# A change to a kernel

A Trainium2 kernel in Tile for eight cores. Each change is traced through the code before it is run; then its result is given, and at the end why.

## The inputs

From the reference program:

~~~python
D_MODEL = 1024
BATCH = 1
SEQ = 256
DEPTH = 1
DEC_BATCH = 1
DEC_SEQ = 4096
PAST_LEN = 512
GRID_W = 64
CHUNK = 128
ROWS_PER_CHUNK = CHUNK // GRID_W
D_MIX = D_MODEL
D_A = D_MIX // 2
D_B = D_MIX - D_A
HEAD_A = 64
H_A = D_A // HEAD_A
H_B = 8
HEAD_B = D_B // H_B
LORA_W = 64
LORA_A = 64
D_IN = 3 * D_A + D_A + 2 * LORA_W + 2 * LORA_A + 3 * D_B
NORM_EPS = 1e-6
GN_EPS = 6.4e-4
DECAY_OFFSET = 0.5
L2_EPS = 1e-12
kernel_name = 'bidir_rwkv7_chunk_gmlp_hybrid_step'
_drawn_inputs = setup_float32
def setup_float32(seed: int = 0) -> dict:
    key = jax.random.key(0)
    ks = jax.random.split(key, 32)
    f32 = jnp.float32
    nrm = lambda k, shape, s: s * jax.random.normal(k, shape, f32)
    st_shape = (DEC_BATCH, DEPTH, H_A, HEAD_A, HEAD_A)
    return {
        'x_prompt': nrm(ks[0], (BATCH, SEQ, D_MODEL), 1.0),
        'x_sample': nrm(ks[1], (DEC_BATCH, DEC_SEQ, D_MODEL), 1.0),
        'c': nrm(ks[2], (DEC_BATCH, D_MODEL), 1.0),
        'state_fwd': nrm(ks[3], st_shape, 1.0),
        'state_bwd': nrm(ks[4], st_shape, 1.0),
        'c_ctx': nrm(ks[5], (D_MODEL,), 1.0),
        'ln_pre': 1.0 + nrm(ks[6], (DEPTH, D_MODEL), 0.05),
        'ln_post': 1.0 + nrm(ks[7], (DEPTH, D_MODEL), 0.05),
        'w_mod': nrm(ks[8], (DEPTH, D_MODEL, 3 * D_MODEL), 0.5 * D_MODEL ** -0.5),
        'b_mod': nrm(ks[9], (DEPTH, 3 * D_MODEL), 0.02),
        'w_in': nrm(ks[10], (DEPTH, D_MODEL, D_IN), D_MODEL ** -0.5),
        'ts_mu': 0.25 + nrm(ks[11], (DEPTH, 2, 3 * D_A), 0.1),
        'w0': nrm(ks[12], (DEPTH, 2, D_A), 0.5),
        'w_up': nrm(ks[13], (DEPTH, 2, LORA_W, D_A), 0.5 * LORA_W ** -0.5),
        'a0': nrm(ks[14], (DEPTH, 2, D_A), 0.2),
        'a_up': nrm(ks[15], (DEPTH, 2, LORA_A, D_A), 0.5 * LORA_A ** -0.5),
        'k_k': 0.85 + nrm(ks[16], (DEPTH, 2, D_A), 0.05),
        'k_a': 1.0 + nrm(ks[17], (DEPTH, 2, D_A), 0.05),
        'r_k': nrm(ks[18], (DEPTH, 2, H_A, HEAD_A), 0.1),
        'gn_w': 1.0 + nrm(ks[19], (DEPTH, D_A), 0.05),
        'gn_b': nrm(ks[20], (DEPTH, D_A), 0.02),
        'sgu_ln_g': 1.0 + nrm(ks[21], (DEPTH, D_B), 0.05),
        'sgu_ln_b': nrm(ks[22], (DEPTH, D_B), 0.02),
        'w_s': nrm(ks[23], (DEPTH, H_B, CHUNK, CHUNK), CHUNK ** -0.5),
        'b_s': 1.0 + nrm(ks[24], (DEPTH, H_B, CHUNK), 0.1),
        'w_out': nrm(ks[25], (DEPTH, D_MIX, D_MODEL), D_MIX ** -0.5),
    }
def setup_float32(seed=0):
    import zlib
    import numpy as np
    out = dict(_drawn_inputs(seed))
    spreads = {}
    factors = {'state_fwd': 8.0,
     'state_bwd': 8.0,
     'ln_post': 3.847,
     'gn_w': 7.265,
     'gn_b': 40.31,
     'sgu_ln_g': 6.514,
     'sgu_ln_b': 36.21,
     'b_s': 3.208,
     'r_k': 3.412}
    for name, (base, spread) in spreads.items():
        noise = np.random.default_rng([zlib.crc32(name.encode()), seed]).standard_normal(out[name].shape)
        drawn = base * np.exp(spread * noise) if base else spread * noise
        out[name] = __import__('jax').numpy.asarray(drawn.astype(out[name].dtype))
    for name, factor in factors.items():
        out[name] = (out[name] * factor).astype(out[name].dtype)
    return out
def setup_inputs():
    return {k: jnp.asarray(v).astype(jnp.bfloat16) for k, v in setup_float32(0).items()}
~~~

## The kernel

This version passes the check below. Parts that the changes do not touch are left out, as marked.

~~~python
import math
import numpy as np
import ml_dtypes
import concourse.bass as bass
import concourse.tile as tile
from concourse import mybir
from concourse.kernels.custom_comms.mesh import tile_mesh_allgather_device, tile_mesh_alltoall_device
from concourse.libnrt import PhysicalAddress, get_dma_mask_from_physical, logical_to_physical_core_id
BF = mybir.dt.bfloat16
F32 = mybir.dt.float32
ACT = mybir.ActivationFunctionType
ALU = mybir.AluOpType
EG = [list(range(8))]
L = 546
PO = 514
NC = 9
CK = 64
CDEC = math.exp(-0.5)
def input_shard_spec():
    m = ("core_a", "core_b", "hbm")
    return {"w_mod": (None, None, m), "b_mod": (None, m)}
def _consts():
    P = np.arange(128)
# ... lines 24 to 27 left out
    def add(name, a):
        nonlocal off
        a = np.asarray(a, np.float32).reshape(128, -1)
        cols[name] = (off, a.shape[1])
        arrs.append(a)
        off += a.shape[1]
# ... lines 34 to 41 left out
    def vari(a, b):
        return [a, b, np.where(top, a, b)]
    def dbl(a):
        return np.concatenate([a, a], 1)
    def kinds(v):
        a, b = [(-gt, -lt), (ge, le)], [(-lt, -gt), (ge, le)]
        return np.concatenate([vari(*p)[v] for k in (a, b) for p in k], 1)
# ... lines 49 to 53 left out
    tt = np.arange(544)
# ... lines 55 to 77 left out
def _flags():
    f = np.ones((8, 5), np.float32)
    f[:, 4] = 1 - np.arange(8) % 2
    f[0, 0] = 0
    f[7, 1] = 0
    f[0, 2] = 0
    f[7, 3] = 0
    return f.astype(ml_dtypes.bfloat16)
def kernel(tc, ins, outs):
    nc = tc.nc
    PE, V, S, G = nc.tensor, nc.vector, nc.scalar, nc.gpsimd
    load = {"a": 0.0, "v": 0.0}
    def ncols(ap):
        n = 1
        for s in ap.shape[1:]:
            n *= s
        return n
    def evac(out, in_, eng=None):
        n = ncols(in_)
        ca, cv = 190 + 0.83 * n, 70 + 1.04 * n
        if eng is None:
            eng = "a" if load["a"] + ca <= load["v"] + cv else "v"
        if eng == "a":
            load["a"] += ca
            return S.copy(out, in_)
        load["v"] += cv
        return V.tensor_copy(out, in_)
    def act(out, in_, func, **kw):
        load["a"] += 200 + 0.83 * ncols(in_)
        return S.activation(out, in_, func, **kw)
    def tt(out, a, b, op=ALU.mult, eng=None, psum=False):
        if eng is G:
            return G.tensor_tensor(out, a, b, op=op)
        load["v"] += 70 + (1.04 if psum else 0.55) * ncols(out)
        return V.tensor_tensor(out, a, b, op=op)
    def mm(out, lhsT, rhs, start=True, stop=True):
        return PE.matmul(out, lhsT, rhs, start=start, stop=stop, skip_group_check=True)
    SYNC = mybir.DependencyInfo(mybir.DependencyClass.Sync, mybir.DependencyReason.DATA)
    xs, xp = ins["x_sample"], ins["x_prompt"]
    w_in, w_out = ins["w_in"], ins["w_out"]
    out_p, out_s, out_f, out_b = outs
    pid = nc.partition_id()
# ... lines 120 to 126 left out
    pst = ExitStack()
    PS = {"p": pst.enter_context(tc.psum_pool(name="ps", bufs=1)), "n": 3}
    def mmt(name="mm"):
        return PS["p"].tile([128, 1024], F32, tag="mm", bufs=PS["n"], name=name)
    def bgt(name="bg"):
        return PS["p"].tile([128, 512], F32, tag="bg", bufs=2, name=name)
    cst = pers.tile([128, carr.shape[1]], BF, name="cst")
    idt = pers.tile([128, 128], BF, name="idt")
    nc.sync.dma_start(idt[:], idtab[:, :])
    def C(name):
        o, n = ccol[name]
        return cst[:, o:o + n]
    idn = idt[:]
    i64 = C("i64")
    flg = pers.tile([128, 5], BF, name="flg")
    epsn = pers.tile([128, 5], F32, name="epsn")
# ... lines 143 to 148 left out
    gmp = gms.enter_context(tc.sbuf_pool(name="gmp", bufs=1))
    p1 = ExitStack()
    wp = p1.enter_context(tc.sbuf_pool(name="wp", bufs=1))
    hT = gmp.tile([128, 8, 548], BF, name="hT")
    eps_ = ExitStack()
    ep = eps_.enter_context(tc.sbuf_pool(name="ep", bufs=1))
    prm = pers.tile([128, 128], F32, name="prm")
    R = {}
    nrow = [0, 0]
    def ldgroup(tile_, eng, items):
        n0 = nrow[1]
        for name, ap, n in items:
            R[name] = nrow[1]
            eng.dma_start(tile_[nrow[1] - n0:nrow[1] - n0 + n, :], ap)
            nrow[1] += n
        return n0, nrow[1] - n0
    def ldfin(tile_, n0, n):
        pps = mmt("pps")
        ppsb = pps[:].bitcast(BF)
        PE.transpose(ppsb[:, 0:n], tile_[0:n, :], idn[0:n, 0:n])
        V.tensor_copy(prm[:, n0:n0 + n], ppsb[:, 0:n])
    def pr(name, i, n=1):
        return prm[:, R[name] + i:R[name] + i + n]
    prow = ep.tile([128, 128], BF, name="prow")
# ... lines 173 to 176 left out
    wm = ep.tile([128, 8, 384], BF, name="wm")
    nc.sync.dma_start(wm[:], ins["w_mod"][0].rearrange("(k p) n -> p k n", p=128))
    ldfin(prow, *g0)
    thc = ep.tile([128, 16], F32, name="thc")
    S.activation(thc[:], pr("c", 0, 16), ACT.Tanh, scale=0.5)
    sc = ep.tile([128, 8, 2], BF, name="sc")
    V.scalar_tensor_tensor(sc[:].rearrange("p k w -> p w k"), thc[:].rearrange("p (w k) -> p w k", w=2), 1.0,
                           pr("c", 0, 16).rearrange("p (w k) -> p w k", w=2), op0=ALU.add, op1=ALU.mult)
    xt = [ep.tile([128, 1024], BF, name="xt%d" % i) for i in range(5)]
# ... lines 186 to 196 left out
    mmine = pers.tile([128, 6], F32, name="mmine")
    for j in range(3):
        V.tensor_scalar(mmine[:, 2 * j:2 * j + 2], mps[:, 2 * j:2 * j + 2], 0.5, pr("bmod", j), op0=ALU.mult, op1=ALU.add)
    mall = pers.tile([128, 8, 6], F32, name="mall")
    tile_mesh_allgather_device(tc, mall[:], mmine[:], "R p f -> S p R f", replica_groups=EG)
    prow2 = ep.tile([128, 128], BF, name="prow2")
# ... lines 203 to 218 left out
    shift = pers.tile([128, 2, 8], F32, name="shift")
    got_mod = V.tensor_copy(shift[:], mv[:, :, 0:8])
    asc = pers.tile([128, 2, 8], F32, name="asc")
    V.scalar_tensor_tensor(asc[:], mv[:, :, 8:16], 1.0, pr("lnpre", 0, 8).unsqueeze(1).to_broadcast([128, 2, 8]),
                           op0=ALU.add, op1=ALU.mult)
    gp = pers.tile([128, 2, 8], F32, name="gp")
    tt(gp[:], mv[:, :, 16:24], pr("lnpost", 0, 8).unsqueeze(1).to_broadcast([128, 2, 8]))
    ssq = ep.tile([128, 8], F32, name="ssq")
    G.memset(ssq[:], 1.0)
    rsx = ep.tile([128, 8], F32, name="rsx")
    xn = []
    for i in range(5):
        n = 128 if i < 4 else 36
        junk = ep.tile([128, 1024], BF, tag="junk", bufs=2, name="junk")
# ... lines 233 to 238 left out
    for i in range(5):
        n = 128 if i < 4 else 36
        t = ep.tile([128, 1024], BF, tag="xn%d" % i, name="xn")
# ... lines 242 to 247 left out
    tmpe = ep.tile([128, 8, 36], F32, name="tmpe")
    for w_, a, b, dst in ((1, 0, 34, hT[:, :, 514:548]), (0, 34, 36, hT[:, :, 0:514:513])):
# ... lines 250 to 267 left out
    def wload(name, c0, n):
        t = gmp.tile([128, 8, 512], BF, tag="win", bufs=3, name="win")
        for q in range(2):
            dm = nc.sync.dma_start(t[:, 4 * q:4 * q + 4, 0:n], w_in[0, 512 * q:512 * q + 512, c0:c0 + n].rearrange("(k p) n -> p k n", p=128))
            if name != "k":
                tc.add_manual_dep(dm.ins, got_mod.ins.name, SYNC, reason="modulation exchange first")
        wpieces[name] = t
    def proj(wfn):
        pt = mmt("pj")
        for k in range(8):
            mm(pt[:, 0:512], wfn(k), hT[:, k, 0:512], start=(k == 0), stop=(k == 7))
            mm(pt[:, 512:548], wfn(k), hT[:, k, 512:548], start=(k == 0), stop=(k == 7))
        return pt
    def c1(name, j):
        return lambda k: wpieces[name][:, k, 128 * j:128 * j + 128]
    mu = [[None] * 12 for _ in range(3)]
    muc = wp.tile([128, 3, 12], F32, name="muc")
# ... lines 285 to 291 left out
    rT = rkvp.tile([128, 4, L], BF, name="rT")
    kT = rkvp.tile([128, 4, L], BF, name="kT")
    vT = pers.tile([128, 4, L], BF, name="vT")
    def shifted(dst, base, j, name, bg):
        i = base + j
        for h in range(2 if bg else 1):
            o, n = (273 * h, 273) if bg else (0, L)
            if bg:
                pt = bgt("pj")
                for k in range(8):
                    mm(pt[:, 0:275], wpieces[name][:, k, 128 * j:128 * j + 128], hT[:, k, o:o + 275], start=(k == 0), stop=(k == 7))
            else:
                pt = proj(c1(name, j))
            t = wp.tile([128, L], F32, tag="pre", bufs=2, name="pre")
            act(t[:, 0:n], pt[:, 1:n + 1], ACT.Identity, scale=muc[:, 2, i:i + 1])
            load["v"] += 2 * (70 + 1.04 * n)
            V.scalar_tensor_tensor(t[:, 0:n], pt[:, 0:n], muc[:, 0, i:i + 1], t[:, 0:n], op0=ALU.mult, op1=ALU.add)
            V.scalar_tensor_tensor(dst[:, j, o:o + n], pt[:, 2:n + 2], muc[:, 1, i:i + 1], t[:, 0:n], op0=ALU.mult, op1=ALU.add)
# ... lines 310 to 313 left out
    dm = nc.sync.dma_start(cst[:], ctab[:, :])
    tc.add_manual_dep(dm.ins, got_mod.ins.name, SYNC, reason="modulation exchange first")
    for j in range(4):
        shifted(kT, 4, j, "k", False)
    wup = wp.tile([128, 2, 512], BF, name="wup")
    aup = wp.tile([128, 2, 512], BF, name="aup")
    w0r = wp.tile([128, 2, 512], BF, name="w0r")
# ... lines 321 to 326 left out
    pt = proj(c1("lo", 0))
    twd = wp.tile([128, L], BF, name="twd")
    act(twd[:], pt[:, 1:547], ACT.Tanh)
    pt = proj(c1("lo", 1))
    adT = wp.tile([128, L], BF, name="adT")
    evac(adT[:], pt[:, 1:547])
    tok = [(128 * i, 128) for i in range(4)] + [(PO, 32)]
# ... lines 334 to 337 left out
    dps = ExitStack()
    dp = dps.enter_context(tc.sbuf_pool(name="dp", bufs=1))
    sqk = dp.tile([128, 4, L], BF, tag="tha", name="sqk")
    tt(sqk[:], kT[:], kT[:])
    kkp = wp.tile([128, 8], F32, name="kkp")
    V.tensor_tensor(kkp[:], pr("kk", 0, 8), pr("kk", 0, 8), op=ALU.mult)
    k2s = wp.tile([128, 8, 16], BF, name="k2s")
    tt(k2s[:], C("selk").rearrange("p (a b) -> p a b", a=8), kkp[:].unsqueeze(2).to_broadcast([128, 8, 16]))
    kkrow = wp.tile([16, 1024], BF, tag="kkrow", name="kkrow")
    nc.scalar.dma_start(kkrow[:], ins["k_k"].rearrange("o d n -> o (d n)").to_broadcast([16, 1024]))
    sTk = wp.tile([16, 1024], BF, name="sTk")
    tt(sTk[:], C("selkT")[0:16, :], kkrow[:])
    pt = mmt("ss")
# ... lines 351 to 353 left out
    rs16b = wp.tile([16, L], BF, name="rs16b")
    load["v"] += 700
    rs16 = wp.tile([16, L], F32, tag="kkrow", name="rs16")
# ... lines 357 to 359 left out
    KR = pers.tile([128, 2, 4, 2, 576], BF, name="KR")
    BK = pers.tile([128, 2, 4, 2, 576], BF, name="BK")
    for t in (KR, BK):
        G.memset(t[:, :, :, :, 544:576], 0.0)
    GC = pers.tile([128, 2, 4, NC], F32, name="GC")
    rkd = rkvp.tile([128, 2, 4, L], BF, name="rkd")
    kac = wp.tile([128, 2, 8], F32, name="kac")
    V.tensor_scalar(kac[:, 0, :], pr("ka", 0, 8), 0.5, None, op0=ALU.mult)
    V.tensor_scalar(kac[:, 1, :], pr("ka", 0, 8), -0.5, 1.0, op0=ALU.mult, op1=ALU.add)
    a0h = wp.tile([128, 8], F32, name="a0h")
    V.tensor_scalar(a0h[:], pr("a0", 0, 8), 0.5, None, op0=ALU.mult)
    def s16(ap):
        return ap.rearrange("p j (c t) -> p j c t", t=64)
    for d in range(2):
        tha = dp.tile([128, 4, L], BF, tag="tha", name="tha")
        fk = dp.tile([128, 4, L], BF, tag="fk", name="fk")
        kk = dp.tile([128, 4, L], BF, tag="kk", name="kk")
        E = dp.tile([128, 4, NC, 65], BF, tag="E", name="E")
        ei = dp.tile([128, 4, 544], BF, tag="ei", name="ei")
        th = dp.tile([128, 5, 512], BF, tag="th", name="th")
        for i, (t0, n) in enumerate(tok):
            pt = mmt("lw")
            mm(pt[0:n, 0:512], twd[:, t0:t0 + n], wup[:, d, :], start=True, stop=False)
# ... lines 383 to 414 left out
        V.tensor_copy(GC[:, d, :, 8], E[:, :, 8, 32 * (1 - d)])
        tt(fk[:], fk[:], kT[:])
        tt(rkd[:, d], rT[:], fk[:], eng=G)
        V.tensor_scalar(tha[:], tha[:], 0.5, 0.5, op0=ALU.mult, op1=ALU.add)
        tt(tha[:], tha[:], kk[:])
        ie, xe = 1 - d, d
        for (src, o, dsta, dstb) in (
            (kk, xe, KR[:, d, :, 0, 0:512], KR[:, d, :, 0, 512:544]),
            (rT, ie, KR[:, d, :, 1, 0:512], KR[:, d, :, 1, 512:544]),
        ):
            en = G if src is rT else None
            tt(s16(dsta), s16(src[:, :, 0:512]), E[:, :, 0:8, o:o + 64], eng=en)
            tt(dstb, src[:, :, PO:PO + 32], E[:, :, 8, o:o + 32], eng=en)
        for a, src in ((0, tha), (1, fk)):
            tt(BK[:, d, :, a, 0:512], src[:, :, 0:512], ei[:, :, 0:512])
            tt(BK[:, d, :, a, 512:544], src[:, :, PO:PO + 32], ei[:, :, 512:544])
    dps.close()
    mixT = pers.tile([128, 8, L], BF, name="mixT")
    rkb = wp.tile([128, 8, 128], BF, name="rkb")
    tt(rkb[:], C("blk").unsqueeze(1).to_broadcast([128, 8, 128]), pr("rk", 0, 8).unsqueeze(2).to_broadcast([128, 8, 128]))
    sza = pers.tile([128, 4, L], BF, name="sza")
    bon = pers.tile([128, 4, L], BF, name="bon")
    for m in range(4):
        pt = mmt("bo")
        for d in range(2):
            lh = rkb[:, 4 * d + m, :]
            mm(pt[:, 0:512], lh, rkd[:, d, m, 0:512], start=(d == 0), stop=(d == 1))
            mm(pt[:, 512:L], lh, rkd[:, d, m, 512:L], start=(d == 0), stop=(d == 1))
        tt(bon[:, m, :], vT[:, m, :], pt[:, 0:L], psum=True)
    wst = gmp.tile([128, 8, 128], BF, tag="vn", name="wst")
    wsTs = gmp.tile([128, 8, 128], BF, name="wsTs")
    nc.scalar.dma_start(wst[:], ins["w_s"][0].rearrange("g p q -> p g q"))
    pt = mmt("wt")
    ptb = pt[:].bitcast(BF)
    for g in range(8):
        PE.transpose(ptb[:, 128 * g:128 * g + 128], wst[:, g, :], idn)
    V.tensor_copy(wsTs[:].rearrange("p g n -> p (g n)"), ptb[:, 0:1024])
    wsp = gmp.tile([32, 8, 128], BF, tag="vn", name="wsp")
    nc.scalar.dma_start(wsp[:], ins["w_s"][0, :, bass.ds((pid * 32) % 128, 32), :].rearrange("g p q -> p g q"))
    wsTp = gmp.tile([128, 8, 32], BF, name="wsTp")
    pt = mmt("wt2")
    ptb = pt[:].bitcast(BF)
    for g in range(8):
        PE.transpose(ptb[:, 32 * g:32 * g + 32], wsp[:, g, :], idn[0:32, 0:32])
    V.tensor_copy(wsTp[:].rearrange("p g n -> p (g n)"), ptb[:, 0:256])
    bsr = gmp.tile([128, 8, 128], BF, name="bsr")
    bsp = gmp.tile([128, 8, 32], BF, name="bsp")
    G.memset(bsr[:], 0.0)
    G.memset(bsp[:], 0.0)
    nc.scalar.dma_start(bsr[0:1], ins["b_s"][:, :, :])
    nc.scalar.dma_start(bsp[0:1], ins["b_s"][:, :, bass.ds((pid * 32) % 128, 32)])
    lnb = gmp.tile([128, 512], BF, name="lnb")
    nc.scalar.dma_start(lnb[:], ins["sgu_ln_b"][:, :].to_broadcast([128, 512]))
    Cs = gmp.tile([128, 4, 128], BF, name="Cs")
    Cp = gmp.tile([128, 4, 32], BF, name="Cp")
    pt = mmt("cs2")
    for g in range(8):
        ct, f = g // 2, g % 2
        o = pt[64 * f:64 * f + 64, 128 * ct:128 * ct + 128]
        mm(o, lnb[:, 64 * g:64 * g + 64], wsTs[:, g, :], start=True, stop=False)
        mm(o, C("ones")[:, 0:64], bsr[:, g, :], start=False, stop=True)
        o = pt[64 * f:64 * f + 64, 512 + 32 * ct:512 + 32 * ct + 32]
        mm(o, lnb[:, 64 * g:64 * g + 64], wsTp[:, g, :], start=True, stop=False)
        mm(o, C("ones")[:, 0:64], bsp[:, g, :], start=False, stop=True)
    V.tensor_copy(Cs[:].rearrange("p a b -> p (a b)"), pt[:, 0:512])
    V.tensor_copy(Cp[:].rearrange("p a b -> p (a b)"), pt[:, 512:640])
    vn = gmp.tile([128, 5, 512], BF, tag="vn", name="vn")
    def vbtile(i):
        t0, n = (1 + 128 * i, 128) if i < 4 else (515, 32)
        pt = bgt("vb")
        for k in range(8):
            mm(pt[0:n, :], hT[:, k, t0:t0 + n], wpieces["vb"][:, k, :], start=(k == 0), stop=(k == 7))
        st6 = gmp.tile([128, 6], F32, tag="st6", bufs=2, name="st6")
        mvs = gmp.tile([128, 2], F32, tag="mvs", bufs=2, name="mvs")
        vrs = gmp.tile([128, 1], F32, tag="vrs", bufs=2, name="vrs")
        load["v"] += 1500
        V.bn_stats(st6[0:n], pt[0:n, :])
        V.bn_aggr(mvs[0:n], st6[0:n])
        V.tensor_scalar(vrs[0:n], mvs[0:n, 1:2], 1e-6, None, op0=ALU.add)
        G.tensor_tensor(vrs[0:n], vrs[0:n], epsn[0:n, 1:2], op=ALU.pow)
        V.tensor_scalar(vn[0:n, i, :], pt[0:n, :], mvs[0:n, 0:1], vrs[0:n], op0=ALU.subtract, op1=ALU.mult)
    vbtile(4)
    vmine = nc.dram_tensor("vmine", [32, 512], BF)
    vall = nc.dram_tensor("vall", [8, 32, 512], BF)
    nc.sync.dma_start(vmine[:, :], vn[0:32, 4, :])
    tile_mesh_allgather_device(tc, vall[:, :, :], vmine[:, :], replica_groups=EG)
    vnp = gmp.tile([128, 512], BF, name="vnp")
# ... lines 502 to 504 left out
    def background():
        def bproj(name, j, h):
            pt = bgt()
            for k in range(8):
                mm(pt[:, 0:273], wpieces[name][:, k, 128 * j:128 * j + 128], hT[:, k, 1 + 273 * h:274 + 273 * h], start=(k == 0), stop=(k == 7))
            return pt[:, 0:273]
        def silu2(dst, pt):
            t = gmp.tile([128, 273], BF, tag="tz", bufs=2, name="tz")
            act(t[:], pt, ACT.Tanh, scale=0.5)
            load["v"] += 400
            V.scalar_tensor_tensor(dst, t[:], 1.0, pt, op0=ALU.add, op1=ALU.mult)
        for i in range(4):
            vbtile(i)
        hs = [slice(0, 273), slice(273, L)]
        for m in range(4):
            for h in range(2):
                silu2(sza[:, m, hs[h]], bproj("za", m, h))
            load["v"] += 700
            V.scalar_tensor_tensor(bon[:, m, :], bon[:, m, :], pr("gnb", m), sza[:, m, :], op0=ALU.add, op1=ALU.mult)
        for ct in range(4):
            uz = gmp.tile([128, L], BF, tag="uz", bufs=2, name="uz")
            for h in range(2):
                silu2(uz[:, hs[h]], bproj("zb", ct, h))
            for h in range(2):
                tt(uz[:, hs[h]], uz[:, hs[h]], bproj("u", ct, h), psum=True)
            pt = bgt("gm")
            pt2 = bgt("gm2")
            for f in range(2):
                g = 2 * ct + f
                for i in range(4):
                    mm(pt[64 * f:64 * f + 64, 128 * i:128 * i + 128], vn[:, i, 64 * g:64 * g + 64], wsTs[:, g, :])
                mm(pt2[64 * f:64 * f + 64, 0:32], vnp[:, 64 * g:64 * g + 64], wsTp[:, g, :])
            sg = gmp.tile([128, 544], BF, tag="sg", bufs=2, name="sg")
            load["v"] += 800
            V.scalar_tensor_tensor(sg[:, 0:512].rearrange("p (i n) -> p i n", i=4), pt[:, 0:512].rearrange("p (i n) -> p i n", i=4),
                                   pr("lng", ct), Cs[:, ct, :].unsqueeze(1).to_broadcast([128, 4, 128]), op0=ALU.mult, op1=ALU.add)
            V.scalar_tensor_tensor(sg[:, 512:544], pt2[:, 0:32], pr("lng", ct), Cp[:, ct, :], op0=ALU.mult, op1=ALU.add)
            tt(mixT[:, 4 + ct, 0:512], sg[:, 0:512], uz[:, 0:512])
            tt(mixT[:, 4 + ct, PO:PO + 32], sg[:, 512:544], uz[:, PO:PO + 32])
    yrs = ExitStack()
    yrp = yrs.enter_context(tc.sbuf_pool(name="yrp", bufs=1))
    YR = yrp.tile([128, 2, 8, 544], BF, name="YR")
    GSm = yrp.tile([128, 2, 2, 4, 128], BF, name="GSm")
    stk = yrp.tile([128, 2, 2, 8, 64], BF, name="stk")
    G.tensor_copy(stk[0:64].rearrange("p d a h n -> p (d a h) n"), idn[0:64, 0:64].unsqueeze(1).to_broadcast([64, 32, 64]))
    gps = ExitStack()
    gp_ = gps.enter_context(tc.sbuf_pool(name="gp_", bufs=1))
    mPP = C("mP").rearrange("p (v h k n) -> p v h k n", v=3, h=2, k=2)
    load["a"] = load["v"] = 0.0
    mK = C("mK").rearrange("p (v s n) -> p v s n", v=3, s=2)
    def gt(shape, tag, bufs=2):
        return gp_.tile(shape, BF, tag=tag, bufs=bufs, name=tag)
    SP0 = gt([128, 2, 4, 128], "sp0", 1)
    V.memset(SP0[:], 0.0)
    P0s = [gt([128, 2, 2, 2, 128], "p0b%d" % i, 1) for i in range(2)]
    RBs = [gt([128, 2, 2, 2, 128], "rbb%d" % i, 1) for i in range(2)]
    for i in range(2):
        V.memset(P0s[i][:], 0.0)
        (V, G, G)[i].memset(RBs[i][:], 0.0)
    for hh in range(2):
        V.tensor_copy(SP0[64 * hh:64 * hh + 64, :, :, 64:128].rearrange("p a b n -> p (a b) n"),
                      idn[64 * hh:64 * hh + 64, 64 * hh:64 * hh + 64].unsqueeze(1).to_broadcast([64, 8, 64]))
    H2 = [slice(0, 64), slice(64, 128)]
    vA = {}
    def vtok(i):
# ... lines 570 to 572 left out
        pt = mmt("tv")
        if i < 4:
            for j in range(4):
                mm(pt[:, 128 * j:128 * j + 128], vT[:, j, 128 * i:128 * i + 128], idn)
            evac(t[:].rearrange("p j e n -> p (j e n)"), pt[:, 0:512])
        else:
            V.memset(t[:], 0.0)
            for s in range(2):
                for j in range(4):
                    mm(pt[64 * s:64 * s + 32, 128 * j:128 * j + 128], vT[:, j, PO:PO + 32], idn)
                evac(t[64 * s:64 * s + 32].rearrange("p j e n -> p (j e n)"), pt[64 * s:64 * s + 32, 0:512])
        vA[i] = t
    state = [SP0[:, 0], SP0[:, 1]]
    def hgroup(tile_i, dd, P0, Rb):
        prompt = tile_i == 4
        ds = [0, 1] if prompt else [dd, dd]
# ... lines 589 to 591 left out
        FJ = [(f, jj) for jj in range(2) for f in range(2)]
# ... lines 593 to 609 left out
        def level(src, lev, e):
            X_, T_, XT_ = src
# ... lines 612 to 614 left out
            def go(p, h, out, lhsT, rhs):
                mm(out, lhsT, rhs, start=(p, h) not in first, stop=True)
                first.add((p, h))
            for h in range(2):
                o = H2[h]
                for u in range(2):
                    for p in range(2):
                        P = H2[p]
# ... lines 623 to 630 left out
                for p in range(2):
                    P = H2[p]
# ... lines 633 to 696 left out
        gb = gt([128, 2, 2, 2, 128], "gb")
# ... lines 698 to 712 left out
        for hh in range(2):
# ... lines 714 to 717 left out
        for hh in range(2):
# ... lines 719 to 744 left out
        H = gt([128, 2, 4, 64], "H")
# ... lines 746 to 766 left out
        py = mmt("y")
# ... lines 768 to 790 left out
        for g_ in list(live):
# ... lines 792 to 798 left out
    late = lps.enter_context(tc.sbuf_pool(name="late", bufs=1))
    GSx = late.tile([128, 4, 2, 2, 128], BF, name="GSx")
    V.tensor_copy(GSx[:, :, :, :, 0:64].rearrange("p j a d n -> p (a d) j n"), GSm[:, :, :, :, 0:64].rearrange("p a d j n -> p (a d) j n"))
    pt = mmt("pst")
# ... lines 803 to 809 left out
    for hh in range(2):
        r = slice(64 * hh, 64 * hh + 64)
        evac(GSx[r, :, :, :, 64:128].rearrange("p j a d n -> p (a d) j n"), pb[r, hh].rearrange("p a d j n -> p (a d) j n"), eng="av"[hh])
    hb = late.tile([128, 8, 4, 64], BF, name="hb")
    V.memset(hb[:], 0.0)
    GAb = late.tile([128, 8, 2, 128], BF, name="GAb")
    V.memset(GAb[:], 0.0)
    s0 = late.tile([64, 2, 2, 64], BF, name="s0")
    for d, nm in ((0, "state_fwd"), (1, "state_bwd")):
        nc.scalar.dma_start(s0[:, d], ins[nm][0, 0, bass.ds((pid // 2) * 2, 2)].rearrange("h v k -> v h k"))
    pt = mmt("s0")
# ... lines 821 to 825 left out
    xpp = xps.enter_context(tc.sbuf_pool(name="xpp", bufs=1))
    GA = xpp.tile([128, 8, 256], BF, name="GA")
    tile_mesh_alltoall_device(tc, GA[:], GSx[:].rearrange("p j a d n -> p (j a) (d n)"), replica_groups=EG)
    gav = GA[:].rearrange("p r (d n) -> p r d n", d=2)
    for hh in range(2):
        r = slice(64 * hh, 64 * hh + 64)
        (V.tensor_copy if hh else S.copy)(GAb[r, :, :, r], gav[r, :, :, 64:128])
    for i in range(8):
# ... lines 834 to 839 left out
    RX = xpp.tile([128, 8, 256], BF, name="RX")
    tile_mesh_alltoall_device(tc, RX[:], hb[:].rearrange("p r q n -> p r (q n)"), replica_groups=EG)
    rxv = RX[:].rearrange("p s (q n) -> p s q n", q=4)
    gnr = late.tile([128, 512], BF, name="gnr")
    nc.scalar.dma_start(gnr[:], ins["gn_w"][:, :].to_broadcast([128, 512]))
    xrs = []
    for i, (t0, n) in enumerate(tok):
        xr = late.tile([128, 1024], BF, name="xr%d" % i)
        nc.sync.dma_start(xr[0:n, :], xs[0, bass.ds(pid * 512 + t0, n), :] if i < 4 else xp[0, bass.ds(pid * 32, 32), :])
        xrs.append(xr)
    background()
    wo = []
    for h in range(2):
        t = gmp.tile([128, 8, 512], BF, tag="win", bufs=3, name="wo")
        nc.sync.dma_start(t[:], w_out[0, :, 512 * h:512 * h + 512].rearrange("(k p) n -> p k n", p=128))
        wo.append(t)
    gbc = late.tile([128, 2, 1024], BF, name="gbc")
    for w_ in range(2):
        pt = mmt("gb")
        for k in range(8):
            dgt = late.tile([128, 128], BF, tag="dgt", bufs=2, name="dgt")
            G.tensor_scalar(dgt[:], idn, gp[:, w_, k:k + 1], 0.0, op0=ALU.mult, op1=ALU.add)
            mm(pt[:, 128 * k:128 * k + 128], C("ones"), dgt[:])
        evac(gbc[:, w_], pt[:])
    sqd = late.tile([128, 1], F32, name="sqd")
    S.activation(sqd[:], epsn[:, 0:1], ACT.Sqrt)
    pst.close()
    pst = ExitStack()
    PS["p"], PS["n"] = pst.enter_context(tc.psum_pool(name="ps3", bufs=1)), 4
    for e in range(2):
# ... lines 870 to 872 left out
    def finish(t0, n, prompt):
        def pm(t):
            return t[:, 0:4 * n].rearrange("p (m n) -> p m n", m=4)
        bb = slice(t0, t0 + n)
        rb_ = slice(512, 544) if prompt else bb
        a = int(prompt)
        py_ = mmt("y0")
        for m in range(4):
            for d in range(2):
                for e in range(2):
                    mm(py_[64 * e:64 * e + 64, n * m:n * m + n], stk[:, d, a, 2 * m + e, :], YR[:, d, 2 * m + e, rb_],
                       start=(m == 0 and d == 0), stop=(d == 1))
        y = xpp.tile([128, 4, 128], BF, tag="y", bufs=2, name="y")
        S.copy(y[:, :, 0:n], pm(py_))
        pc_ = mmt("yc")
        mm(pc_[:, 0:4 * n].rearrange("p (m n) -> p m n", m=4), C("cen"), y[:, :, 0:n])
        sq = xpp.tile([128, 4, 128], BF, tag="sq", bufs=2, name="sq")
        S.activation(sq[:, :, 0:n], pm(pc_), ACT.Square)
        ysz = xpp.tile([128, 4, 128], BF, tag="ysz", bufs=2, name="ysz")
        tt(ysz[:, :, 0:n], pm(pc_), sza[:, :, bb], psum=True)
        for m in range(4):
            mm(pc_[0:n, 512:520], sq[:, m, 0:n], C("selg").rearrange("p (m n) -> p m n", m=4)[:, m, :], start=(m == 0), stop=(m == 3))
        r8 = xpp.tile([128, 8], F32, tag="r8", bufs=2, name="r8")
        S.activation(r8[0:n], pc_[0:n, 512:520], ACT.Sqrt, bias=epsn[0:n, 2:3])
        V.reciprocal(r8[0:n], r8[0:n])
        rx_ = xpp.tile([128, 512], BF, tag="rx", bufs=2, name="rx")
        tt(rx_[0:n].rearrange("p (h c) -> p h c", h=8), gnr[0:n].rearrange("p (h c) -> p h c", h=8),
           r8[0:n].unsqueeze(2).to_broadcast([n, 8, 64]))
        pr_ = mmt("rb")
        for m in range(4):
            mm(pr_[:, n * m:n * m + n], rx_[0:n, 128 * m:128 * m + 128], idn[0:n, 0:n], start=(m == 0), stop=True)
        tt(ysz[:, :, 0:n], ysz[:, :, 0:n], pm(pr_), psum=True)
        tt(mixT[:, 0:4, bb], ysz[:, :, 0:n], bon[:, :, bb], op=ALU.add)
    land = [nc.dram_tensor("land%d" % i, [8, n, 1024], BF) for i, (t0, n) in enumerate(tok)]
    ots = []
    for i, (t0, n) in enumerate(tok):
        w_ = 0 if i < 4 else 1
        if i == 0:
            finish(*tok[0], False)
        if i < 4:
            finish(*tok[i + 1], i == 3)
        pt = mmt("op")
        for kt in range(8):
            for hh in range(2):
                mm(pt[0:n, 512 * hh:512 * hh + 512], mixT[:, kt, t0:t0 + n], wo[hh][:, kt, :], start=(kt == 0), stop=(kt == 7))
        xr = xrs[i]
        junk = xpp.tile([128, 1024], BF, tag="junk", bufs=1, name="junk")
        rr = xpp.tile([128, 1], F32, tag="rr", bufs=2, name="rr")
        S.activation(junk[0:n], pt[0:n, :], ACT.Square, accum_out=rr[0:n])
        S.activation(rr[0:n], rr[0:n], ACT.Sqrt, scale=1.0 / 1024, bias=epsn[0:n, 4:5])
        V.reciprocal(rr[0:n], rr[0:n])
        ot = xpp.tile([128, 1024], BF, tag="ot%d" % i, name="ot")
        V.scalar_tensor_tensor(ot[0:n], pt[0:n, :], rr[0:n], gbc[0:n, w_], op0=ALU.mult, op1=ALU.mult)
        tt(ot[0:n], ot[0:n], xr[0:n, :], op=ALU.add)
        ots.append(ot)
    pt = mmt("fs")
    pb = pt[:].bitcast(BF)[:, 0:1024].rearrange("p (d j n) -> p d j n", d=2, j=4)
# ... lines 930 to 932 left out
    fin = xpp.tile([64, 2, 8, 64], BF, name="fin")
# ... lines 934 to 950 left out
        for i, (t0, n) in enumerate(tok):
# ... lines 952 to 964 left out
~~~

## The check

Each version is built for the chip and then run in the instruction-level simulator with its race detector on. The run must end, and the outputs must be finite and agree with the reference within bounds. A version can fail by a data race, a semaphore race, a deadlock, NaN or inf, wrong values, a read of memory that it has not written, or a refusal by the build. The simulator fills memory that was never written with NaN and refuses most reads of bytes that still belong to an earlier tile. Tile gives a tile its slot at its first write; tiles of one tag take their slots in the order in which the code first writes them, while other ready work may be reordered; a deadlock over slots is found when the kernel is built. The race detector takes semaphore waits and drains, with what follows from them, as order. Queue order serves between TensorE's matmuls and transposes, except in the row-tile case below; on another engine it does not order a compute instruction's write after an earlier compute instruction's read, whatever the distance. It also counts as data races, when nothing orders them, two engines on one PSUM bank and 32-partition quadrant, reads included; two matmuls from different row tiles of one tiling mode into one bank and quadrant; and two Pool instructions in which different Q7 cores both read or both write the same 16 partitions, the cores being counted from each operand's start partition. A wait on an engine's compute instruction covers its earlier compute instructions. Most reads of SBUF or PSUM bytes last written under another tensor's name are refused, padding included.

## Change 1, to the kernel above

~~~diff
--- before.py
+++ after.py
@@ -315,6 +315,54 @@
     tc.add_manual_dep(dm.ins, got_mod.ins.name, SYNC, reason="modulation exchange first")
     for j in range(4):
         shifted(kT, 4, j, "k", False)
+    ones = gmp.tile([128, 64], BF, name="ones")
+    V.memset(ones[:], 1.0)
+    wst = gmp.tile([128, 8, 128], BF, tag="vn", name="wst")
+    wsTs = gmp.tile([128, 8, 128], BF, name="wsTs")
+    nc.scalar.dma_start(wst[:], ins["w_s"][0].rearrange("g p q -> p g q"))
+    pt = bgt("wt")
+    ptb = pt[:].bitcast(BF)
+    for g in range(8):
+        PE.transpose(ptb[:, 128 * g:128 * g + 128], wst[:, g, :], idn)
+    V.tensor_copy(wsTs[:].rearrange("p g n -> p (g n)"), ptb[:, 0:1024])
+    wsp = gmp.tile([32, 8, 128], BF, tag="vn", name="wsp")
+    nc.scalar.dma_start(wsp[:], ins["w_s"][0, :, bass.ds((pid * 32) % 128, 32), :].rearrange("g p q -> p g q"))
+    wsTp = gmp.tile([128, 8, 32], BF, name="wsTp")
+    pt = bgt("wt2")
+    ptb = pt[:].bitcast(BF)
+    for g in range(8):
+        PE.transpose(ptb[:, 32 * g:32 * g + 32], wsp[:, g, :], idn[0:32, 0:32])
+    V.tensor_copy(wsTp[:].rearrange("p g n -> p (g n)"), ptb[:, 0:256])
+    bsr = gmp.tile([128, 8, 128], BF, name="bsr")
+    bsp = gmp.tile([128, 8, 32], BF, name="bsp")
+    G.memset(bsr[:], 0.0)
+    G.memset(bsp[:], 0.0)
+    nc.scalar.dma_start(bsr[0:1], ins["b_s"][:, :, :])
+    nc.scalar.dma_start(bsp[0:1], ins["b_s"][:, :, bass.ds((pid * 32) % 128, 32)])
+    lnb = gmp.tile([128, 512], BF, name="lnb")
+    nc.scalar.dma_start(lnb[:], ins["sgu_ln_b"][:, :].to_broadcast([128, 512]))
+    Cs = gmp.tile([128, 4, 128], BF, name="Cs")
+    Cp = gmp.tile([128, 4, 32], BF, name="Cp")
+    pt, pt2 = bgt("cs2"), bgt("cs3")
+    for g in range(8):
+        ct, f = g // 2, g % 2
+        o = pt[64 * f:64 * f + 64, 128 * ct:128 * ct + 128]
+        mm(o, lnb[:, 64 * g:64 * g + 64], wsTs[:, g, :], start=True, stop=False)
+        mm(o, ones[:, 0:64], bsr[:, g, :], start=False, stop=True)
+        o = pt2[64 * f:64 * f + 64, 32 * ct:32 * ct + 32]
+        mm(o, lnb[:, 64 * g:64 * g + 64], wsTp[:, g, :], start=True, stop=False)
+        mm(o, ones[:, 0:64], bsp[:, g, :], start=False, stop=True)
+    V.tensor_copy(Cs[:].rearrange("p a b -> p (a b)"), pt[:, 0:512])
+    V.tensor_copy(Cp[:].rearrange("p a b -> p (a b)"), pt2[:, 0:128])
+    gpb = wp.tile([128, 16], BF, name="gpb")
+    V.tensor_copy(gpb[:], gp[:].rearrange("p w k -> p (w k)"))
+    pt = bgt("gpt")
+    ptb = pt[:].bitcast(BF)
+    PE.transpose(ptb[0:16, 0:128], gpb[:], idn)
+    gpr = wp.tile([16, 128], BF, name="gpr")
+    V.tensor_copy(gpr[:], ptb[0:16, 0:128])
+    gdr = nc.dram_tensor("gdr", [16, 128], BF)
+    nc.scalar.dma_start(gdr[:, :], gpr[:])
     wup = wp.tile([128, 2, 512], BF, name="wup")
     aup = wp.tile([128, 2, 512], BF, name="aup")
     w0r = wp.tile([128, 2, 512], BF, name="w0r")
@@ -337,7 +385,7 @@
     wload("zb", 3328, 512)
     dps = ExitStack()
     dp = dps.enter_context(tc.sbuf_pool(name="dp", bufs=1))
-    sqk = dp.tile([128, 4, L], BF, tag="tha", name="sqk")
+    sqk = dp.tile([128, 4, L], BF, tag="tha", bufs=2, name="sqk")
     tt(sqk[:], kT[:], kT[:])
     kkp = wp.tile([128, 8], F32, name="kkp")
     V.tensor_tensor(kkp[:], pr("kk", 0, 8), pr("kk", 0, 8), op=ALU.mult)
@@ -371,11 +419,11 @@
     def s16(ap):
         return ap.rearrange("p j (c t) -> p j c t", t=64)
     for d in range(2):
-        tha = dp.tile([128, 4, L], BF, tag="tha", name="tha")
-        fk = dp.tile([128, 4, L], BF, tag="fk", name="fk")
-        kk = dp.tile([128, 4, L], BF, tag="kk", name="kk")
-        E = dp.tile([128, 4, NC, 65], BF, tag="E", name="E")
-        ei = dp.tile([128, 4, 544], BF, tag="ei", name="ei")
+        tha = dp.tile([128, 4, L], BF, tag="tha", bufs=2, name="tha")
+        fk = dp.tile([128, 4, L], BF, tag="fk", bufs=2, name="fk")
+        kk = dp.tile([128, 4, L], BF, tag="kk", bufs=2, name="kk")
+        E = dp.tile([128, 4, NC, 65], BF, tag="E", bufs=2, name="E")
+        ei = dp.tile([128, 4, 544], BF, tag="ei", bufs=2, name="ei")
         th = dp.tile([128, 5, 512], BF, tag="th", name="th")
         for i, (t0, n) in enumerate(tok):
             pt = mmt("lw")
@@ -414,7 +462,7 @@
         V.tensor_copy(GC[:, d, :, 0:8], E[:, :, 0:8, 64 * (1 - d)])
         V.tensor_copy(GC[:, d, :, 8], E[:, :, 8, 32 * (1 - d)])
         tt(fk[:], fk[:], kT[:])
-        tt(rkd[:, d], rT[:], fk[:], eng=G)
+        tt(rkd[:, d], rT[:], fk[:], eng=None if d else G)
         V.tensor_scalar(tha[:], tha[:], 0.5, 0.5, op0=ALU.mult, op1=ALU.add)
         tt(tha[:], tha[:], kk[:])
         ie, xe = 1 - d, d
@@ -422,9 +470,8 @@
             (kk, xe, KR[:, d, :, 0, 0:512], KR[:, d, :, 0, 512:544]),
             (rT, ie, KR[:, d, :, 1, 0:512], KR[:, d, :, 1, 512:544]),
         ):
-            en = G if src is rT else None
-            tt(s16(dsta), s16(src[:, :, 0:512]), E[:, :, 0:8, o:o + 64], eng=en)
-            tt(dstb, src[:, :, PO:PO + 32], E[:, :, 8, o:o + 32], eng=en)
+            tt(s16(dsta), s16(src[:, :, 0:512]), E[:, :, 0:8, o:o + 64])
+            tt(dstb, src[:, :, PO:PO + 32], E[:, :, 8, o:o + 32])
         for a, src in ((0, tha), (1, fk)):
             tt(BK[:, d, :, a, 0:512], src[:, :, 0:512], ei[:, :, 0:512])
             tt(BK[:, d, :, a, 512:544], src[:, :, PO:PO + 32], ei[:, :, 512:544])
@@ -435,49 +482,11 @@
     sza = pers.tile([128, 4, L], BF, name="sza")
     bon = pers.tile([128, 4, L], BF, name="bon")
     for m in range(4):
-        pt = mmt("bo")
-        for d in range(2):
-            lh = rkb[:, 4 * d + m, :]
-            mm(pt[:, 0:512], lh, rkd[:, d, m, 0:512], start=(d == 0), stop=(d == 1))
-            mm(pt[:, 512:L], lh, rkd[:, d, m, 512:L], start=(d == 0), stop=(d == 1))
-        tt(bon[:, m, :], vT[:, m, :], pt[:, 0:L], psum=True)
-    wst = gmp.tile([128, 8, 128], BF, tag="vn", name="wst")
-    wsTs = gmp.tile([128, 8, 128], BF, name="wsTs")
-    nc.scalar.dma_start(wst[:], ins["w_s"][0].rearrange("g p q -> p g q"))
-    pt = mmt("wt")
-    ptb = pt[:].bitcast(BF)
-    for g in range(8):
-        PE.transpose(ptb[:, 128 * g:128 * g + 128], wst[:, g, :], idn)
-    V.tensor_copy(wsTs[:].rearrange("p g n -> p (g n)"), ptb[:, 0:1024])
-    wsp = gmp.tile([32, 8, 128], BF, tag="vn", name="wsp")
-    nc.scalar.dma_start(wsp[:], ins["w_s"][0, :, bass.ds((pid * 32) % 128, 32), :].rearrange("g p q -> p g q"))
-    wsTp = gmp.tile([128, 8, 32], BF, name="wsTp")
-    pt = mmt("wt2")
-    ptb = pt[:].bitcast(BF)
-    for g in range(8):
-        PE.transpose(ptb[:, 32 * g:32 * g + 32], wsp[:, g, :], idn[0:32, 0:32])
-    V.tensor_copy(wsTp[:].rearrange("p g n -> p (g n)"), ptb[:, 0:256])
-    bsr = gmp.tile([128, 8, 128], BF, name="bsr")
-    bsp = gmp.tile([128, 8, 32], BF, name="bsp")
-    G.memset(bsr[:], 0.0)
-    G.memset(bsp[:], 0.0)
-    nc.scalar.dma_start(bsr[0:1], ins["b_s"][:, :, :])
-    nc.scalar.dma_start(bsp[0:1], ins["b_s"][:, :, bass.ds((pid * 32) % 128, 32)])
-    lnb = gmp.tile([128, 512], BF, name="lnb")
-    nc.scalar.dma_start(lnb[:], ins["sgu_ln_b"][:, :].to_broadcast([128, 512]))
-    Cs = gmp.tile([128, 4, 128], BF, name="Cs")
-    Cp = gmp.tile([128, 4, 32], BF, name="Cp")
-    pt = mmt("cs2")
-    for g in range(8):
-        ct, f = g // 2, g % 2
-        o = pt[64 * f:64 * f + 64, 128 * ct:128 * ct + 128]
-        mm(o, lnb[:, 64 * g:64 * g + 64], wsTs[:, g, :], start=True, stop=False)
-        mm(o, C("ones")[:, 0:64], bsr[:, g, :], start=False, stop=True)
-        o = pt[64 * f:64 * f + 64, 512 + 32 * ct:512 + 32 * ct + 32]
-        mm(o, lnb[:, 64 * g:64 * g + 64], wsTp[:, g, :], start=True, stop=False)
-        mm(o, C("ones")[:, 0:64], bsp[:, g, :], start=False, stop=True)
-    V.tensor_copy(Cs[:].rearrange("p a b -> p (a b)"), pt[:, 0:512])
-    V.tensor_copy(Cp[:].rearrange("p a b -> p (a b)"), pt[:, 512:640])
+        for o, n in ((0, 273), (273, 273)):
+            pt = bgt("bo")
+            for d in range(2):
+                mm(pt[:, 0:n], rkb[:, 4 * d + m, :], rkd[:, d, m, o:o + n], start=(d == 0), stop=(d == 1))
+            tt(bon[:, m, o:o + n], vT[:, m, o:o + n], pt[:, 0:n], psum=True)
     vn = gmp.tile([128, 5, 512], BF, tag="vn", name="vn")
     def vbtile(i):
         t0, n = (1 + 128 * i, 128) if i < 4 else (515, 32)
@@ -546,7 +555,6 @@
     YR = yrp.tile([128, 2, 8, 544], BF, name="YR")
     GSm = yrp.tile([128, 2, 2, 4, 128], BF, name="GSm")
     stk = yrp.tile([128, 2, 2, 8, 64], BF, name="stk")
-    G.tensor_copy(stk[0:64].rearrange("p d a h n -> p (d a h) n"), idn[0:64, 0:64].unsqueeze(1).to_broadcast([64, 32, 64]))
     gps = ExitStack()
     gp_ = gps.enter_context(tc.sbuf_pool(name="gp_", bufs=1))
     mPP = C("mP").rearrange("p (v h k n) -> p v h k n", v=3, h=2, k=2)
@@ -555,12 +563,13 @@
     def gt(shape, tag, bufs=2):
         return gp_.tile(shape, BF, tag=tag, bufs=bufs, name=tag)
     SP0 = gt([128, 2, 4, 128], "sp0", 1)
-    V.memset(SP0[:], 0.0)
+    G.memset(SP0[:], 0.0)
     P0s = [gt([128, 2, 2, 2, 128], "p0b%d" % i, 1) for i in range(2)]
     RBs = [gt([128, 2, 2, 2, 128], "rbb%d" % i, 1) for i in range(2)]
     for i in range(2):
-        V.memset(P0s[i][:], 0.0)
-        (V, G, G)[i].memset(RBs[i][:], 0.0)
+        G.memset(P0s[i][:], 0.0)
+        G.memset(RBs[i][:], 0.0)
+    G.tensor_copy(stk[0:64].rearrange("p d a h n -> p (d a h) n"), idn[0:64, 0:64].unsqueeze(1).to_broadcast([64, 32, 64]))
     for hh in range(2):
         V.tensor_copy(SP0[64 * hh:64 * hh + 64, :, :, 64:128].rearrange("p a b n -> p (a b) n"),
                       idn[64 * hh:64 * hh + 64, 64 * hh:64 * hh + 64].unsqueeze(1).to_broadcast([64, 8, 64]))
@@ -576,7 +585,7 @@
                 mm(pt[:, 128 * j:128 * j + 128], vT[:, j, 128 * i:128 * i + 128], idn)
             evac(t[:].rearrange("p j e n -> p (j e n)"), pt[:, 0:512])
         else:
-            V.memset(t[:], 0.0)
+            G.memset(t[:], 0.0)
             for s in range(2):
                 for j in range(4):
                     mm(pt[64 * s:64 * s + 32, 128 * j:128 * j + 128], vT[:, j, PO:PO + 32], idn)
@@ -811,9 +820,9 @@
         r = slice(64 * hh, 64 * hh + 64)
         evac(GSx[r, :, :, :, 64:128].rearrange("p j a d n -> p (a d) j n"), pb[r, hh].rearrange("p a d j n -> p (a d) j n"), eng="av"[hh])
     hb = late.tile([128, 8, 4, 64], BF, name="hb")
-    V.memset(hb[:], 0.0)
+    G.memset(hb[:], 0.0)
     GAb = late.tile([128, 8, 2, 128], BF, name="GAb")
-    V.memset(GAb[:], 0.0)
+    G.memset(GAb[:], 0.0)
     s0 = late.tile([64, 2, 2, 64], BF, name="s0")
     for d, nm in ((0, "state_fwd"), (1, "state_bwd")):
         nc.scalar.dma_start(s0[:, d], ins[nm][0, 0, bass.ds((pid // 2) * 2, 2)].rearrange("h v k -> v h k"))
@@ -829,7 +838,7 @@
     gav = GA[:].rearrange("p r (d n) -> p r d n", d=2)
     for hh in range(2):
         r = slice(64 * hh, 64 * hh + 64)
-        (V.tensor_copy if hh else S.copy)(GAb[r, :, :, r], gav[r, :, :, 64:128])
+        got_ga = (V.tensor_copy if hh else S.copy)(GAb[r, :, :, r], gav[r, :, :, 64:128])
     for i in range(8):
         for d in range(2):
             pt = mmt("pf")
@@ -840,12 +849,16 @@
     RX = xpp.tile([128, 8, 256], BF, name="RX")
     tile_mesh_alltoall_device(tc, RX[:], hb[:].rearrange("p r q n -> p r (q n)"), replica_groups=EG)
     rxv = RX[:].rearrange("p s (q n) -> p s q n", q=4)
+    def held(dm):
+        tc.add_manual_dep(dm.ins, got_ga.ins.name, SYNC, reason="state exchange first")
     gnr = late.tile([128, 512], BF, name="gnr")
-    nc.scalar.dma_start(gnr[:], ins["gn_w"][:, :].to_broadcast([128, 512]))
+    held(nc.sync.dma_start(gnr[:], ins["gn_w"][:, :].to_broadcast([128, 512])))
+    gbc = late.tile([128, 2, 1024], BF, name="gbc")
+    held(nc.sync.dma_start(gbc[:].rearrange("p w n -> p (w n)"), gdr[:, :].rearrange("a b -> (a b)").unsqueeze(0).to_broadcast([128, 2048])))
     xrs = []
     for i, (t0, n) in enumerate(tok):
         xr = late.tile([128, 1024], BF, name="xr%d" % i)
-        nc.sync.dma_start(xr[0:n, :], xs[0, bass.ds(pid * 512 + t0, n), :] if i < 4 else xp[0, bass.ds(pid * 32, 32), :])
+        held(nc.sync.dma_start(xr[0:n, :], xs[0, bass.ds(pid * 512 + t0, n), :] if i < 4 else xp[0, bass.ds(pid * 32, 32), :]))
         xrs.append(xr)
     background()
     wo = []
@@ -853,19 +866,22 @@
         t = gmp.tile([128, 8, 512], BF, tag="win", bufs=3, name="wo")
         nc.sync.dma_start(t[:], w_out[0, :, 512 * h:512 * h + 512].rearrange("(k p) n -> p k n", p=128))
         wo.append(t)
-    gbc = late.tile([128, 2, 1024], BF, name="gbc")
-    for w_ in range(2):
-        pt = mmt("gb")
-        for k in range(8):
-            dgt = late.tile([128, 128], BF, tag="dgt", bufs=2, name="dgt")
-            G.tensor_scalar(dgt[:], idn, gp[:, w_, k:k + 1], 0.0, op0=ALU.mult, op1=ALU.add)
-            mm(pt[:, 128 * k:128 * k + 128], C("ones"), dgt[:])
-        evac(gbc[:, w_], pt[:])
+    part = []
+    for i, (t0, n) in enumerate(tok):
+        pa_ = late.tile([128, 1024], BF, name="part%d" % i)
+        for hh in range(2):
+            pt = bgt("pa")
+            for kt in range(4, 8):
+                mm(pt[0:n, :], mixT[:, kt, t0:t0 + n], wo[hh][:, kt, :], start=(kt == 4), stop=(kt == 7))
+            evac(pa_[0:n, 512 * hh:512 * hh + 512], pt[0:n, :])
+        part.append(pa_)
     sqd = late.tile([128, 1], F32, name="sqd")
     S.activation(sqd[:], epsn[:, 0:1], ACT.Sqrt)
     pst.close()
     pst = ExitStack()
-    PS["p"], PS["n"] = pst.enter_context(tc.psum_pool(name="ps3", bufs=1)), 4
+    ps3 = pst.enter_context(tc.psum_pool(name="ps3", bufs=1))
+    def fbt(name):
+        return ps3.tile([128, 512], F32, tag="f1", bufs=6, name=name)
     for e in range(2):
         for d in range(2):
             (V.tensor_copy if d else S.copy)(stk[64:128, d, :, e::2, :].rearrange("p a j n -> p j a n"),
@@ -876,7 +892,7 @@
         bb = slice(t0, t0 + n)
         rb_ = slice(512, 544) if prompt else bb
         a = int(prompt)
-        py_ = mmt("y0")
+        py_ = fbt("y0")
         for m in range(4):
             for d in range(2):
                 for e in range(2):
@@ -884,38 +900,44 @@
                        start=(m == 0 and d == 0), stop=(d == 1))
         y = xpp.tile([128, 4, 128], BF, tag="y", bufs=2, name="y")
         S.copy(y[:, :, 0:n], pm(py_))
-        pc_ = mmt("yc")
-        mm(pc_[:, 0:4 * n].rearrange("p (m n) -> p m n", m=4), C("cen"), y[:, :, 0:n])
+        yield
+        pc_ = fbt("yc")
+        mm(pm(pc_), C("cen"), y[:, :, 0:n])
         sq = xpp.tile([128, 4, 128], BF, tag="sq", bufs=2, name="sq")
         S.activation(sq[:, :, 0:n], pm(pc_), ACT.Square)
         ysz = xpp.tile([128, 4, 128], BF, tag="ysz", bufs=2, name="ysz")
         tt(ysz[:, :, 0:n], pm(pc_), sza[:, :, bb], psum=True)
+        yield
         for m in range(4):
-            mm(pc_[0:n, 512:520], sq[:, m, 0:n], C("selg").rearrange("p (m n) -> p m n", m=4)[:, m, :], start=(m == 0), stop=(m == 3))
+            mm(py_[0:n, 0:8], sq[:, m, 0:n], C("selg").rearrange("p (m n) -> p m n", m=4)[:, m, :], start=(m == 0), stop=(m == 3))
         r8 = xpp.tile([128, 8], F32, tag="r8", bufs=2, name="r8")
-        S.activation(r8[0:n], pc_[0:n, 512:520], ACT.Sqrt, bias=epsn[0:n, 2:3])
+        S.activation(r8[0:n], py_[0:n, 0:8], ACT.Sqrt, bias=epsn[0:n, 2:3])
         V.reciprocal(r8[0:n], r8[0:n])
         rx_ = xpp.tile([128, 512], BF, tag="rx", bufs=2, name="rx")
         tt(rx_[0:n].rearrange("p (h c) -> p h c", h=8), gnr[0:n].rearrange("p (h c) -> p h c", h=8),
            r8[0:n].unsqueeze(2).to_broadcast([n, 8, 64]))
-        pr_ = mmt("rb")
+        yield
+        pr_ = fbt("rb")
         for m in range(4):
             mm(pr_[:, n * m:n * m + n], rx_[0:n, 128 * m:128 * m + 128], idn[0:n, 0:n], start=(m == 0), stop=True)
         tt(ysz[:, :, 0:n], ysz[:, :, 0:n], pm(pr_), psum=True)
         tt(mixT[:, 0:4, bb], ysz[:, :, 0:n], bon[:, :, bb], op=ALU.add)
+        yield
     land = [nc.dram_tensor("land%d" % i, [8, n, 1024], BF) for i, (t0, n) in enumerate(tok)]
     ots = []
-    for i, (t0, n) in enumerate(tok):
+    def project(i):
+        t0, n = tok[i]
         w_ = 0 if i < 4 else 1
-        if i == 0:
-            finish(*tok[0], False)
-        if i < 4:
-            finish(*tok[i + 1], i == 3)
-        pt = mmt("op")
-        for kt in range(8):
+        pt = ps3.tile([128, 1024], F32, tag="op", name="op")
+        for hh in range(2):
+            o = pt[0:n, 512 * hh:512 * hh + 512]
+            mm(o, idn[0:n, 0:n], part[i][0:n, 512 * hh:512 * hh + 512], start=True, stop=False)
+        yield
+        for kt in range(4):
             for hh in range(2):
-                mm(pt[0:n, 512 * hh:512 * hh + 512], mixT[:, kt, t0:t0 + n], wo[hh][:, kt, :], start=(kt == 0), stop=(kt == 7))
-        xr = xrs[i]
+                mm(pt[0:n, 512 * hh:512 * hh + 512], mixT[:, kt, t0:t0 + n], wo[hh][:, kt, :], start=False, stop=(kt == 3))
+            if kt == 1:
+                yield
         junk = xpp.tile([128, 1024], BF, tag="junk", bufs=1, name="junk")
         rr = xpp.tile([128, 1], F32, tag="rr", bufs=2, name="rr")
         S.activation(junk[0:n], pt[0:n, :], ACT.Square, accum_out=rr[0:n])
@@ -923,9 +945,22 @@
         V.reciprocal(rr[0:n], rr[0:n])
         ot = xpp.tile([128, 1024], BF, tag="ot%d" % i, name="ot")
         V.scalar_tensor_tensor(ot[0:n], pt[0:n, :], rr[0:n], gbc[0:n, w_], op0=ALU.mult, op1=ALU.mult)
-        tt(ot[0:n], ot[0:n], xr[0:n, :], op=ALU.add)
+        tt(ot[0:n], ot[0:n], xrs[i][0:n, :], op=ALU.add)
         ots.append(ot)
-    pt = mmt("fs")
+        yield
+    def run(*gens):
+        gens = list(gens)
+        while gens:
+            for g_ in list(gens):
+                try:
+                    next(g_)
+                except StopIteration:
+                    gens.remove(g_)
+    fin_ = [finish(*tok[i], i == 4) for i in range(5)]
+    run(fin_[0])
+    for i in range(5):
+        run(project(i), *fin_[i + 1:i + 2])
+    pt = fbt("fs")
     pb = pt[:].bitcast(BF)[:, 0:1024].rearrange("p (d j n) -> p d j n", d=2, j=4)
     for d in range(2):
         for j in range(4):
~~~

### Trace

1. Hunks in order.
   - Early block: `wst`, `wsp` (tag `vn`), `bsr`, `bsp`, `lnb`, `Cs`, `Cp` move up, with a new `ones`; their PSUM moves from `mmt` to `bgt`.
   - New `gpb`, `gpr`, and DRAM `gdr`.
   - `dp`: tags `tha`, `fk`, `kk`, `E`, `ei` get bufs=2. Several Pool products move to VectorE.
   - `bon` is made in halves of 273 in `bgt`, and the old `w_s` block is removed.
   - Memsets of `SP0`, `P0s`, `RBs`, `t`, `hb`, `GAb` and the `stk` copy go through G.
   - `got_ga` is named, and `held` gates the loads of `gnr`, `gbc`, `xr`.
   - The diagonal build of `gbc` is removed. `part0..4` are added in `late`.
   - `ps3` gets tag `f1` with 6 bufs and tag `op`. `finish` and `project` become generators driven by `run`.

2. PSUM banks. The first pool is `mm` 3 × 2 banks plus `bg` 2 × 1 = 8. `ps3` is `f1` 6 × 2 KiB plus `op` 4 KiB = 8 banks. Both fit. `ptb` is 1024 bf16 columns = 2048 bytes, exactly one bank.

3. Slots of `bg` in the early block. Order: `wt`, `wt2`, `cs2`, `cs3`, `gpt`. `cs2` needs the release of `wt`, which follows the copy to `wsTs`. `cs3` needs the copy to `wsTp`. Both releases lie before the `cs2` loop, and `gpt` waits for the copy to `Cs`. No cycle appears. Tag `vn`: `wst`, then `wsp` after the transposes, then `vn` at `vbtile(4)`, the old order.

4. Are the `cs2` groups safe with `start=True` each? For g=0, partitions 0-63 and columns 0-127 get start then accumulate, and the group closes. g=1 uses partitions 64-127. g=2 clears bits in the bank for quadrants 0-1, but g=0 has ended and its data stays, since the Trainium skill's PSUM page says only bits are cleared. The last, g=7, writes columns 384-511, and 96-127 of `cs3`. `Cp` reads 0:128. All are written. `ones` is memset before use, and only row 0 of `bsr` is nonzero, so the sum is b_s.

5. Is `gbc` the same table? `gpb` column 8w+k at partition p is gp[p,w,k]. The transpose puts it at `gpr` row 8w+k, column p, and flattened it is 1024w+128k+p. The old diagonal gave column 128k+p of `gbc[:, w_]`, also through BF. The values agree. `gdr` is written on the scalar queue and read by sync. It is a tracked tensor like `vmine`, so the read waits.

6. VectorE takes the `rT` products: SBUF inputs, BF, legal. `rkd[:,1]` moves likewise. The two `bon` pieces, 0:273 and 273:546, cover L = 546.

7. Could `held` close a cycle? `got_ga` ends as the V copy of the hh=1 half, which needs the first exchange. That exchange reads `GSx` and none of `gnr`, `gbc`, `xr`. Code after the held loads needs them only in `finish` and `project`. The `wo` loads wait for `win` slots freed in `background()`, which reads nothing held. No cycle is seen.

8. `part`. For i=0, kt=4..7 reads `mixT` columns 0:128. For i=4 it reads 514:546, written by `mixT[:, 4 + ct, PO:PO + 32]`. `project(0)` starts both halves of `op` with the identity times `part`, each in its own bank, then adds kt=0..3. For i=4 the identity matmul has K=32 and the rest K=128: different tiling modes, on the in-order PE queue. The sum equals the old one with one bf16 rounding, which is small.

9. `finish`. `py_[0:n, 0:8]` reuses the bank of `y0` after `S.copy` read it, and y0's groups are over. The copy feeds `y`, `pc_` and `sq`, so the matmul also follows by data. `run(fin_[0])` completes before `project(0)`. In the middle, `project(2)` runs beside `fin_[3]`, whose `mixT` columns are 384:512 against 256:384. Last, `project(4)` runs alone after `fin_[4]` ended in the previous `run`. At most `py_`, `pc_`, `pr_` are live, 3 of 6 slots.

10. Space in the `dp` phase: growth is 3·4368+4680+4352 = 22136 bytes. Pieces: `pers` without `cst` about 60198, `gmp` 52556, rT/kT/rkd 17472, `wp` about 20884, `dp` 49392, giving 200502 plus `cst`. The usable room is about 208 KiB, as the Trainium skill's SBUF page gives. This leaves about 12,300 for `cst` and the unprinted tiles.

11. Space in the last phase, per partition.
    - `pers` without `cst`: KR+BK 36864, mixT 8736, vT/sza/bon 13104, small ones 1494: 60198.
    - `gmp`: hT 8768, win 24576, vn 5120, wsTs 2048, wsTp 512, bsr 2048, bsp 512, lnb 1024, Cs+Cp 1280, vnp 1024, tz 1092, uz 2184, sg 2176, ones 128, small 64: 52556.
    - `yrp`: YR 17408, GSm 4096, stk 4096: 25600.
    - `late`: GSx, hb, GAb 12288, s0 512, gnr 1024, xr 10240, gbc 4096, part 10240: 38400.
    - `xpp`: GA+RX 8192, y/sq/ysz/rx 8192, junk 2048, ot 10240, fin 2048: 30720, plus about 150.

    The sum is 207624 without `cst`. All are open together: `project` reads `wo` in `gmp`, `part` in `late` and writes `ot` in `xpp`, while `stk` and `YR` are in use by `finish`.

12. How large is `cst`? `_consts` is partly left out, so only uses count. selkT 1024, selk 128, blk 128, ones 128, cen 128, selg 32, i64 at least 64: 1632 columns. `mP` is 3·2·2·n and `mK` is 3·2·n; at n = 64 that is 768 + 384. Total 2784 columns = 5568 bytes.

13. 207624 + 5568 = 213192, which is about 200 above the page's about 208 KiB (212992), with unprinted tiles and padding still to add. If a mask is 128 wide the excess grows by kilobytes. Without this change's 10240 for `part` and 128 for `ones`, and with the removed `dgt` 512, the same sum is 203336, which fits and agrees with the passing kernel. `part0..4` have distinct names and are all live together, as `xr0..4` are, so they share no slot.

14. Weighing. Values, order and slots close in steps 3 to 9. The one place that does not close is the last phase's SBUF total, over the limit on the smallest plausible widths. It would be met at build, before any run. The uncertainty is the mask width and the exact usable size. The riskiest access otherwise is the reuse of `py_`, closed by `S.copy(y[:, :, 0:n], pm(py_))`. The forecast is a refusal for lack of space.

Verdict before the run: the build refuses it (chance of passing: 42 in 100).

### Result

The version was refused by the build.

~~~text
ValueError: Not enough space for pool "xpp" with 30.125 kb per partition, max_allocated=0 in MemoryType.SB. There was 25.8125 kb per partition left
Pool allocated at kernel.py:835
~~~

## Trying a fix

Steps 11 and 13 found this fault. `xpp` needs 30.125 kb where 25.8125 kb is left, 4416 bytes short, and `part0..4` hold 10240 in `late`. Each `ot` is written only after its `part` was read, so the two can share one slot.

~~~diff
--- before.py
+++ after.py
@@ -869,5 +869,5 @@
     part = []
     for i, (t0, n) in enumerate(tok):
-        pa_ = late.tile([128, 1024], BF, name="part%d" % i)
+        pa_ = xpp.tile([128, 1024], BF, tag="ot%d" % i, name="part%d" % i)
         for hh in range(2):
             pt = bgt("pa")
~~~

`late` sheds 10240 bytes and `xpp` keeps 30.125 kb, so 35.8125 kb is left for it, 5.6875 kb to spare. `ot` waits for the identity matmuls that read its `part`; its operand `pt` already needs them, so no cycle arises. Both tiles use only rows 0:n. What remains is a fault the build hid: the held loads, `gdr`, the generators or left-out code. A pass is more likely than not. Chance of passing: 73 in 100.

The patched version passed the check.

The run confirms that the space fault is gone and that the shared slots bring no deadlock, race or wrong value under the check; the patched version was not run on a chip. The patch cures the fault: five slots hold both sets of tiles. It gives up no overlap that the printed lines show, since each `ot` needs `pt`, whose matmuls already follow the read of `part`. An `ot` in `late` under the tag of its `part` would be another place to mend it.

## Why change 1 failed

The rule comes from the message: a pool must fit in the SBUF bytes left per partition by the pools open with it. `xpp` itself did not grow. Of the printed tiles, `part0..4` add 10240 bytes and `ones` 128, and the dropped `dgt` frees 512, a net 9856. Without that net growth 36288 bytes would be left where 30848 are needed. Those 5440 spare bytes protected the passing kernel.

On a chip. The build refuses this version, so no program exists and nothing reaches a chip.

The trace in hindsight. Steps 11 to 13 decided it by adding up the pools open together. One number is false: step 11's "small 64" for `st6`, `mvs` and `vrs` should be 72 (24 + 8 + 4, twice), before padding. The same step's list for `late` also omits the printed `sqd`, 4 bytes before padding. The cause is unaffected.

Step 12 rested on a guess: `_consts` is left out, and "at n = 64" assumed the mask width. Step 13's excess of 200 was therefore only a sum over guessed and printed tiles; the message gives 4416.

Step 10 reached no finding on the doubled `dp` tags. The patched version keeps them, so that pool fits. It also keeps the reuse of `py_`, the held loads and the `gdr` round trip, and it passes the check.

To carry over. When a change adds bytes to a long-lived pool, as new per-iteration tiles under distinct names and with no shared tag do, add up every SBUF pool open with it, including later ones the change leaves alone. The refusal may name one of those.
